# A change to a kernel

A Trainium2 kernel in raw Bass. Each change is traced through the code before it is run; then its result is given, and at the end why.

## The inputs

From the reference program:

~~~python
D_MODEL = 1024
BATCH = 1
SEQ = 512
DEPTH = 1
CTX_LEN = 256
GRID_W = 64
D_MIX = D_MODEL
RW_WIDTH = D_MIX // 2
RW_HEAD = 64
RW_HEADS = RW_WIDTH // RW_HEAD
DECAY_LORA = 64
AAA_LORA = 64
MLA_WIDTH = D_MIX - RW_WIDTH
MLA_HEADS = 8
QK_NOPE = 64
QK_ROPE = 32
QK_DIM = QK_NOPE + QK_ROPE
V_HEAD = MLA_WIDTH // MLA_HEADS
Q_LORA = 384
KV_LORA = 256
AXIS_DIM = QK_ROPE // 2
ROPE_THETA = 10000.0
Q_BLOCK = 128
NORM_EPS = 1e-6
LNX_EPS = 64e-5
ATTN_SCALE = QK_DIM ** -0.5
N_SHIFT = 3 * RW_WIDTH + 2 * DECAY_LORA + 2 * AAA_LORA
MLA_LAT = Q_LORA + KV_LORA + QK_ROPE
D_IN = N_SHIFT + RW_WIDTH + MLA_LAT + MLA_WIDTH
SPLITS = (N_SHIFT, N_SHIFT + RW_WIDTH, N_SHIFT + RW_WIDTH + MLA_LAT)
DEPTH_2 = 4
N_MIXERS = 3
HEAD_DIM = 64
MIX_WIDTH = D_MODEL
A_HEADS = 16
A_KV_HEADS = 4
A_GROUP = A_HEADS // A_KV_HEADS
A_IN = A_HEADS * HEAD_DIM + 2 * A_KV_HEADS * HEAD_DIM + MIX_WIDTH
B_HEADS = MIX_WIDTH // HEAD_DIM
WIN_H = 8
WIN_W = 16
C_HEADS = MIX_WIDTH // (2 * HEAD_DIM)
def setup_inputs(seed=0):
    out = dict(first_inputs(seed))
    for name, value in second_inputs(seed + 1).items():
        if name != "x":
            out[name + "_2"] = value
    return out
def setup_inputs(seed=0):
    import zlib
    import numpy as np
    out = dict(_drawn_inputs(seed))
    spreads = {}
    factors = {'ada_b': 3.98,
     'norm_g': 3.642,
     'rw_w2': 8.0,
     'rw_a0': 8.0,
     'rw_kk': 7.687,
     'rw_ka': 8.0,
     'rw_lnx_g': 8.0,
     'rw_lnx_b': 8.0,
     'mla_q_norm_g': 8.0,
     'mla_kv_norm_g': 8.0,
     'mla_w_uq': 4.961,
     'norm_g_2': 8.0,
     'ada_b_2': 7.901,
     'a_q_g_2': 8.0,
     'a_k_g_2': 8.0,
     'b_q_g_2': 8.0,
     'b_k_g_2': 8.0,
     'b_rpb_2': 8.0,
     'c_q_g_2': 8.0,
     'c_k_g_2': 8.0,
     'c_lam_q1_2': 64.0,
     'c_lam_k1_2': 64.0,
     'c_lam_q2_2': 7.788,
     'c_lam_k2_2': 22.007,
     'c_subln_g_2': 8.0}
    for name, (base, spread) in spreads.items():
        noise = np.random.default_rng([zlib.crc32(name.encode()), seed]).standard_normal(out[name].shape)
        drawn = base * np.exp(spread * noise) if base else spread * noise
        out[name] = jnp.asarray(drawn.astype(out[name].dtype))
    for name, factor in factors.items():
        out[name] = (out[name] * factor).astype(out[name].dtype)
    return out
~~~

## The kernel

This version passes the check below. Parts that the changes do not touch are left out, as marked.

~~~python
import math
from dataclasses import dataclass
from contextlib import ExitStack, contextmanager
import numpy as np
import concourse.bass as bass
from concourse import mybir
F32 = mybir.dt.float32
ALU = mybir.AluOpType
ACT = mybir.ActivationFunctionType
AX = mybir.AxisListType.X
P = 128
D = 1024
KT = D // P
SEQ, CTX = 512, 256
XT, CT = SEQ // P, CTX // P
NT = XT + CT
# ... lines 17 to 19 left out
WCOLS = 512
RW = 512
HEAD = 64
PAIRS = RW // P
CH = 64
XC, CC = SEQ // CH, CTX // CH
NC = XC + CC
N_SHIFT = 3 * RW + 256
SHIFT_TILES = N_SHIFT // P
Q_LORA, KV_LORA, QK_ROPE, QK_NOPE = 384, 256, 32, 64
# ... lines 30 to 33 left out
GAP = SEQ + 2
US = GAP + CTX
MLA_COL = N_SHIFT + RW
GM_COL = MLA_COL + Q_LORA + KV_LORA + QK_ROPE
PARAMS = [("c", 8), ("c_ctx", 8), ("c_2", 8), ("c_ctx_2", 8), ("ada_b", 24), ("norm_g", 8),
# ... lines 39 to 45 left out
LEVELS = [1, 2, 4, 8, 16, 32]
MASKS = ["up", "low", "up_i", "low_i"] + [f"up{m}" for m in LEVELS] + [f"low{m}" for m in LEVELS] + ["eye"]
# ... lines 48 to 64 left out
    inv = (10000.0 ** (-np.arange(0, axis, 2, dtype=np.float32) / np.float32(axis))).astype(np.float32)
# ... lines 66 to 74 left out
    both = np.stack([c, s]).reshape(2, NT, P, 4 * n)
# ... lines 76 to 82 left out
def col_of(c):
    return c * CH if c < XC else GAP + (c - XC) * CH
def wide(ap, axis, n):
    a = ap.unsqueeze(axis)
    shape = list(a.shape)
    shape[axis] = n
    return a.broadcast_to(shape)
QCOLS, KCOLS, SPAN = 16, 32, 48
# ... lines 91 to 96 left out
    def tick(self, n=1):
        self.count += n
        return self.sem, n
    def now(self):
        return self.sem, self.count
    def at(self, n):
        return self.sem, self.base + n
# ... lines 104 to 109 left out
        self.through = []
        self.chunks = []
# ... lines 112 to 128 left out
        src, rows, width = self.chunks[self.sent]
        for semaphore, count in self.through[self.sent - self.SLOTS]:
# ... lines 131 to 138 left out
        _, rows, width = self.chunks[n]
# ... lines 140 to 148 left out
        self.psum = self.stack.enter_context(nc.psum_tensor("psum", [P, 8 * 512], F32))
# ... lines 150 to 152 left out
    def counter(self, name):
        if name not in self.counters:
            self.counters[name] = Counter(self.stack.enter_context(self.nc.semaphore(name)))
        return self.counters[name]
    def bank(self, i, n=1):
        return self.psum[:, 512 * i:512 * (i + n)]
# ... lines 159 to 233 left out
    last = {}
# ... lines 235 to 243 left out
        last[v] = done
# ... lines 245 to 251 left out
def mod_operands(pr, dve, silu_w, pick, block, step, chunks=1):
# ... lines 253 to 259 left out
    at = 2 * (chunks - 1 - c)
# ... lines 261 to 269 left out
        last = pe.matmul(ps[:, n * f:n * f + n], rows[:, P * f:P * f + P], pick[:, :], start=True, stop=True)
# ... lines 271 to 277 left out
    multiplied, copied, turned, operands = (pr.counter(s) for s in (
        "mod_multiplied", "mod_copied", "mod_turned", "mod_operands"))
# ... lines 280 to 311 left out
            def columns(c):
                pe.wait_ge(*copied.at(c + 1))
                mod_columns(pe, sums(c), rows[:, c % 2, :], pick).then_inc(*turned.tick())
# ... lines 315 to 433 left out
def layer_in_stage(pr, layer, kind, ctx_out, q_t, k_t, v_s, z_s, follow=None):
# ... lines 435 to 441 left out
    seen = {}
# ... lines 443 to 445 left out
        seen[ck] = part + 1
# ... lines 447 to 455 left out
    HALF, KH = WCOLS // 2, KT // 2
# ... lines 457 to 473 left out
        at = 2 * WCOLS + (2 * NT * 64 if rope else 2 * 64)
# ... lines 475 to 487 left out
        left = flat[:, 0:9 * KH * P].rearrange("p (u x k n) -> p u x k n", u=3, x=3, k=KH)
# ... lines 489 to 581 left out
                    parts.tensor(pe, "first")
# ... lines 583 to 930 left out
    src = pr.x_aside.ap().rearrange("p (t n) -> p t n", t=NT)
    sync.dma_start(pr.X[:, :, :], src).then_inc(*pr.counter("x_back").tick(16))
def pair_units(pairs):
    units, groups = [], []
# ... lines 935 to 942 left out
        groups.append(dict(dst=pair["dst"], last=len(units) - 1, z=[t["z"] for t in tiles]))
    return units, groups
def pair_attention(pr, local, pairs, next_mod, spare=None, entry=None):
    (scored, maxed, exped, filled, taken_a, taken_v, summed, scaled, mixed, finished, operands) = (
        pr.counter(s) for s in (
            "at_scored", "at_maxed", "at_exped", "at_turned", "at_moved_a", "at_moved_v", "at_chained", "at_weighted",
            "at_mixed", "at_stored", "mod_operands"))
# ... lines 950 to 952 left out
    units, groups = pair_units(pairs)
# ... lines 954 to 969 left out
    inv = local("inv_total", [P, 4, 4])
# ... lines 971 to 1107 left out
                        last = pe.matmul(OUT[64 * m:64 * m + 64, unit["at"]:unit["at"] + CTX], unit["tiles"][0]["v"][m][kt],
                                         prob_t[:, x:x + 2, :].rearrange("p x q -> p (x q)"), start=(kt == 0), stop=(kt == 1))
# ... lines 1110 to 1296 left out
            parts.tensor(pe, "first")
# ... lines 1298 to 1321 left out
        pairs.append(dict(pair=j, tiles=tiles, dst=q_t[:, j, SEQ:TOK], shape=lambda x: x))
# ... lines 1323 to 1340 left out
        pairs.append(dict(pair=j, tiles=tiles, dst=dst,
                          shape=lambda x: x.rearrange("p (t r c) -> p t r c", t=XT, c=QCOLS)))
    return pairs
def window_attention(pr, local, entry, q_t, k_t, v_s, z_s):
    (scored, biased, maxed, exped, filled, emptied, summed, scaled, mixed, finished, operands) = (
        pr.counter(s) for s in (
            "at_scored", "at_weighted", "at_maxed", "at_exped", "at_turned", "at_moved_a", "at_chained",
            "at_combined", "at_mixed", "at_stored", "mod_operands"))
# ... lines 1349 to 1355 left out
    units, groups = [], []
# ... lines 1357 to 1359 left out
        groups.append(dict(dst=pair["dst"], shape=pair["shape"], last=len(units) - 1, z=[t["z"] for t in pair["tiles"]]))
    n = len(units)
    first_x = min(i for i, u in enumerate(units) if u["window"] is not None)
    SPARE, OUT = pr.bank(6), pr.bank(7)
# ... lines 1364 to 1381 left out
        return emptied.at(max((x for x in spare_users if x < at), default=0))
# ... lines 1383 to 1389 left out
    inv = local("inv_total", [P, 4, 2])
# ... lines 1391 to 1494 left out
        def take_turned(i):
            act.wait_ge(*filled.at(fills["probs", i]))
            if i >= 2:
                act.wait_ge(*mixed.at(i - 1))
            count = 2 * kts(i)
            both = pr.bank(2 * (i % 3), 2).rearrange("p (h x q) -> p h x q", h=2, q=64)
            dst, src = prob_t[:, i % 2, :, 0:count, :], both[:, :, 0:count, :]
            act.activation(dst, src, ACT.Copy).then_inc(*emptied.tick())
# ... lines 1503 to 1531 left out
    def vector(dve, part, beside_second=None):
# ... lines 1533 to 1555 left out
        def mix_values(x, at):
            cols, late = slice(at, at + WCOLS), window[:, 3 * KCOLS:3 * KCOLS + 2]
# ... lines 1558 to 1582 left out
    def gpsimd(pool):
        def mask_table(x):
# ... lines 1585 to 1590 left out
            for m in range(2):
                src = raw[:, m, ::-1, shift:shift + KCOLS][:, :, ::-1].rearrange("p r (x s c) -> p r x s c", x=2, s=2)
                dst = table(x)[:, m, :].rearrange("p (x r s c) -> p r x s c", x=2, r=8, s=2)
                mask = window[:, KCOLS * kind:KCOLS * kind + KCOLS].rearrange("p (x s c) -> p x s c", x=2, s=2)
                for half in range(2):
                    to = 1 - half if kind == 1 else half
# ... lines 1597 to 1615 left out
    def sync(sp, part):
        def load_tables(j):
            if j:
                sp.wait_ge(*masked.at(6 * j))
            for m in range(2):
                src = bass.AP(pr.rpb_wide, (2 * j + m) * 15 * QCOLS * SPAN,
# ... lines 1622 to 1648 left out
def out_homes(local, tiles, z_s, k_t, v_s):
# ... lines 1650 to 1654 left out
    left = flat(z_s)[:, 0:len(tiles) // 2 * 4 * KT // 2 * P].rearrange("p (g x k t) -> p g x k t", x=4, k=KT // 2, t=P)
# ... lines 1656 to 1659 left out
    right = [[values[:, 0:size]] + [keys[:, size * x:size * x + size] for x in range(3)],
             [None] + [second[:, size * x:size * x + size] for x in range(3)]]
    right = [[x if x is None else x.rearrange("p (k n) -> p k n", k=KT // 2) for x in chunk] for chunk in right]
    return left, right, terms.rearrange("p (x n) -> p x n", x=4)
def out_sevens(pr, tiles, m_t, homes):
# ... lines 1665 to 1667 left out
    left, right, terms = homes
    left = [left[:, place] for place in ((1, 0, 2) if len(tiles) == NT else (0, 1))]
    p1, u4, u3, u2 = (terms[:, x, :] for x in range(4))
    n, half_pairs = len(tiles), len(tiles) // 2
    KH, HALF = KT // 2, WCOLS // 2
# ... lines 1673 to 1684 left out
    def left_sums(dve, p):
        a11, a12, a21, a22 = block(p, 0, 0), block(p, 0, 1), block(p, 1, 0), block(p, 1, 1)
        done = 4 * left_order.index(p)
# ... lines 1688 to 1706 left out
    def seven_products(pe, c, p, w, beside=lambda at: None):
# ... lines 1708 to 1757 left out
def layer_out_stage(pr, m_t, z_s, k_t, v_s):
# ... lines 1759 to 1762 left out
    with pr.stage() as (block, local):
# ... lines 1764 to 1792 left out
        def _(dve):
            def gate_of(u):
                c, t = divmod(u, XT)
                cols = slice(WCOLS * c, WCOLS * c + WCOLS)
# ... lines 1797 to 1821 left out
        def _(sync):
            pr.weights.send(sync)
            for u in range(2 * XT):
                c, t = divmod(u, XT)
                cols = slice(WCOLS * c, WCOLS * c + WCOLS)
# ... lines 1827 to 1832 left out
def out_norm_stage(pr, tiles, m_t, bias_col, g_col, next_bank, columns=False, ctx_2=False):
# ... lines 1834 to 1846 left out
    with pr.stage() as (block, local):
# ... lines 1848 to 1946 left out
        def _(dve):
# ... lines 1948 to 1974 left out
            for c in range(2):
                for i, t in enumerate(tiles):
                    v = 0 if t < XT else 1
                    cols = slice(WCOLS * c, WCOLS * c + WCOLS)
# ... lines 1979 to 1999 left out
        def _(pool):
# ... lines 2001 to 2014 left out
            for c in range(2):
                for i, t in enumerate(tiles):
                    cols = slice(WCOLS * c, WCOLS * c + WCOLS)
# ... lines 2018 to 2057 left out
def late_turns(pr, tiles, o_s, z_s, m_t, head_norm, square):
    squared, summed, rooted, normed, gated, turned, moved = (pr.counter(s) for s in (
# ... lines 2060 to 2099 left out
def out_seven_stage(pr, tiles, m_t, z_s, k_t, v_s, bias_col, g_col, next_bank, columns=False, turns=None):
# ... lines 2101 to 2111 left out
    with pr.stage() as (block, local):
# ... lines 2113 to 2284 left out
        def _(pool):
# ... lines 2286 to 2290 left out
            def add(u):
                c, i = divmod(u, n)
                cols = slice(WCOLS * c, WCOLS * c + WCOLS)
# ... lines 2294 to 2342 left out
def first_block(pr):
    a = pr.args
    with ExitStack() as st:
# ... lines 2346 to 2358 left out
        at = 2 * NC * CH + NC * HEAD + XC * HEAD
        lnx = kept[:, at:at + 2 * PAIRS * HEAD].rearrange("p (i q f) -> p i q f", i=2, q=PAIRS)
        with ExitStack() as inner:
# ... lines 2362 to 2370 left out
            masks = ibuf("masks", [P, len(MASKS), CH])
# ... lines 2372 to 2383 left out
def shift_stage(pr, us, gate_s, masks, lora_w, ones, lnx, b):
# ... lines 2385 to 2394 left out
    KH, HALF, CHALF = KT // 2, SEQ // 2, CTX // 2
# ... lines 2396 to 2411 left out
        at = P * ((2 * q + row) % 4)
# ... lines 2413 to 2436 left out
    with pr.stage() as (block, local):
# ... lines 2438 to 2508 left out
        def _(pool):
# ... lines 2510 to 2527 left out
            src = pr.args["b_rpb_2"][0].rearrange("h r c -> (h r) c").rearrange("(p two) c -> p two c", two=2)
# ... lines 2529 to 2533 left out
            src = bass.AP(pr.rpb_pad, KCOLS, [[P, 240], [1, QCOLS], [1, SPAN]])
# ... lines 2535 to 2638 left out
        def _(sync):
# ... lines 2640 to 2642 left out
            sync.dma_start(masks[:, :, :], a["masks"]).then_inc(*loaded.tick(16))
# ... lines 2644 to 2681 left out
        at = 5 * big + small * i
        b[name] = work[:, at:at + small].rearrange("p (d c t) -> p d c t", d=2, c=XC)
    at = 0
# ... lines 2685 to 2694 left out
def rwkv_prepare_stage(pr, p, us, lora, ones, b, lnx, gate_s, mix_t, latent):
# ... lines 2696 to 2703 left out
    v_turned, projected, lat_squared, lat_rooted, normed, turned, moved, z_read, lat_chained = (pr.counter(n) for n in (
# ... lines 2705 to 2717 left out
    columns = {"q": Q_LORA, "kv": KV_LORA + QK_ROPE, "z": RW}
# ... lines 2719 to 2740 left out
    with pr.stage() as (block, local):
# ... lines 2742 to 2746 left out
        def _(act):
# ... lines 2748 to 2768 left out
            def take(x):
                kind, t = units[x]
                ps = lat_bank(x)
                act.wait_ge(*projected.at(x + 1))
                if kind == "z":
                    act.activation(latent["z" if p else "z_early"][t], ps, ACT.Copy, scale=0.5).then_inc(*z_read.tick())
                    if x and x - 1 in lat:
                        move(x - 1)
                    return
                w = width[kind]
                if kind == "kv":
                    act.activation(latent["kr"][:, t, :], ps[:, w:w + QK_ROPE], ACT.Copy)
                if x:
                    act.wait_ge(*lat_squared.at(x))
                if x >= 2:
                    act.wait_ge(*lat_rooted.at(x - 1))
                act.activation(b["lat_square"][:, 0:w], ps[:, 0:w], ACT.Square, accum_out=ss[:, x % 2, :])\
                    .then_inc(*lat_squared.tick())
                if x and x - 1 in lat:
                    move(x - 1)
                if x >= 2:
                    act.wait_ge(*turned.at(x - 1))
                act.wait_ge(*lat_rooted.at(x + 1))
                act.activation(rows[:, x % 2, 0:w], ps[:, 0:w], ACT.Copy, scale=root[:, x % 2, :]).then_inc(*normed.tick())
            def move(x):
# ... lines 2794 to 2796 left out
                act.wait_ge(*turned.at(x + 1))
# ... lines 2798 to 2803 left out
            if p == 0:
                act.activation(gate_rows[:, 0, :], pr.bank(7), ACT.Copy).then_inc(*mod_copied.tick())
            exponentials(0)
            if p == 0:
                act.wait_ge(*mod_multiplied.at(1))
                act.activation(gate_rows[:, 1, :], pr.bank(1), ACT.Copy).then_inc(*mod_copied.tick())
# ... lines 2810 to 2819 left out
        def _(pool):
# ... lines 2821 to 2824 left out
            if p:
                pool.wait_ge(*y_squared.at(1))
                pool.tensor_tensor(stat[:, 3, :], stat[:, 1, :], half[:, 0:XC], ALU.pow).then_inc(*y_rooted.tick())
# ... lines 2828 to 2836 left out
        def _(pe):
            def lora_part(d, j, ctx):
                s = slice(64 * j, 64 * j + 64)
                src = us(SHIFT_TILES - 2 + d)
# ... lines 2841 to 2871 left out
            def turn(x):
# ... lines 2873 to 2879 left out
                last.then_inc(*turned.tick())
# ... lines 2881 to 2947 left out
        def _(dve):
            steps = [0]
            def link(ins):
                steps[0] += 1
                ins.then_inc(*chained.tick())
# ... lines 2953 to 2988 left out
            for d in range(2):
# ... lines 2990 to 3015 left out
                dve.scalar_tensor_tensor(b["a_f"][:, d, :], kk[:, :], -1.0, ex[:, :], ALU.mult, ALU.mult)
                dve.tensor_tensor(b["b_f"][:, d, :], rate[:, :], dec[:, :], ALU.mult)
                dve.tensor_tensor(b["k_f"][:, d, :], kd[:, :], dec[:, :], ALU.mult).then_inc(*used.tick())
                dve.wait_ge(*used.at(d + 1))
                dve.wait_ge(*exps.at(d + 1))
                dve.tensor_tensor(b["r_f"][:, d, :], b["r_f"][:, d, :], r, ALU.mult)
# ... lines 3022 to 3031 left out
            else:
                g = PCOL["ada_b"] + 16
                dve.wait_ge(*mod_turned.at(2))
                dve.tensor_tensor(pr.modulation[:, 16:24, :], gate_sums.rearrange("p (f v) -> p f v", v=2),
                                  wide(pr.par[:, g:g + 8], 2, 2), ALU.add)
            dve.wait_ge(*v_turned.at(1))
            dve.tensor_copy(b["v_tok"][:, 0:XC, :], v_x_ps.rearrange("p (c i) -> p c i", i=HEAD))
            dve.tensor_copy(b["v_tok"][:, XC:NC, :], v_c_ps.rearrange("p (c i) -> p c i", i=HEAD))
# ... lines 3040 to 3046 left out
                sync.dma_start(latent["z"][p - 2], latent["z_early"][p - 2]).then_inc(*z_moved.tick(16))
            for _ in range(len(finished) + (1 if p == 0 else 0)):
                pr.weights.send_next(sync)
            if p >= 2:
                sync.wait_ge(*z_moved.at(16))
# ... lines 3052 to 3084 stand in the diff
    steps = [(li, m, bi) for li, m in enumerate(LEVELS[1:]) for bi in range(4)]
    final = len(LEVELS) - 2
    def segment(seg):
        return (0, XC) if seg == 0 else (XC, NC)
    orders = [order_of(0), order_of(1)]
    def nth(n, d):
        return 2 * n + d + 1
    with pr.stage() as (block, local):
        n_m = b["levels"]
        x_s = local("n_t", [P, 2, NC, CH])
        flat = x_s[:, :, :, :].rearrange("p d c t -> p (d c t)")
        state, u_s = (flat[:, 4 * HEAD * x:4 * HEAD * x + 4 * HEAD].rearrange("p (n d f) -> p n d f", n=2, d=2)
                      for x in range(2))
# ... lines 3098 to 3125 stand in the diff
                a, e = segment(seg)
                width = CH if half is None else CH // 2
                for c in range(a, e):
                    for h in range(2):
                        s = slice(64 * h, 64 * h + 64)
                        out = pr.bank(bank)[s, width * (c - a):width * (c - a) + width]
                        right = rhs[s, d, c, :]
                        if half is not None:
                            out = out.rearrange("p (b m) -> p b m", m=m)
                            right = right.rearrange("p (b two m) -> p b two m", two=2, m=m)[:, :, int(half), :]
                        last = pe.matmul(out, lhs[s, d, c, :], right, start=True, stop=True)
                return last
            def finish(i):
                li, m, bi = steps[i]
                d = batches[bi][0]
# ... lines 3141 to 3148 stand in the diff
                    pe.wait_ge(*masked.at(i - 3))
                    pe.wait_ge(*mirrored.at(i - 3))
                else:
                    pe.wait_ge(*levelled.at(i + 1))
# ... lines 3153 to 3160 stand in the diff
            finish(len(steps) - 1)
            def feature(x, n, d, s):
                at = col_of(orders[d][n])
                return x[s, d, at:at + CH]
            def chunk_of(x, n, d, s):
# ... lines 3166 to 3170 left out
            def to_w_from_values(n, d):
                if n == NC:
                    return
                for s in halves:
                    pe.matmul(scan_ps(W, d)[s], chunk_of(b["m_ak"], n, d, s), v_of(n, d, s), start=True, stop=False)
            def to_w_from_state(n, d):
# ... lines 3177 to 3180 left out
                for s in halves:
                    last = pe.matmul(scan_ps(W, d)[s], feature(b["a_f"], n, d, s), state_of(n, d, s), start=False, stop=True)
# ... lines 3183 to 3187 left out
                    pe.matmul(scan_ps(S, d)[s], chunk_of(b["k_tok"], n, d, s), v_of(n, d, s), start=True, stop=False)
            def to_u(n, d):
# ... lines 3190 to 3192 left out
                for s in halves:
                    last = pe.matmul(scan_ps(U, d)[s], chunk_of(b["inv_t"], n, d, s), w_s[s, d, :], start=True, stop=True)
                last.then_inc(*u_done.tick())
            def to_y_begun(n, d):
                if n < CC:
                    return
                if n > CC:
                    pe.wait_ge(*y_out.at(nth(n - 1 - CC, d)))
                for s in halves:
                    pe.matmul(scan_ps(Y, d)[s], feature(b["r_f"], n, d, s), state_of(n, d, s), start=True, stop=False)
                    pe.matmul(scan_ps(Y, d)[s], chunk_of(b["m_rk"], n, d, s), v_of(n, d, s), start=False, stop=False)
            def to_state(n, d):
                pe.wait_ge(*u_out.at(nth(n, d)))
                if n == NC - 1:
                    return
                for s in halves:
                    last = pe.matmul(scan_ps(S, d)[s], chunk_of(b["b_tok"], n, d, s), u_s[s, n % 2, d, :], start=False, stop=True)
                last.then_inc(*s_done.tick())
            def to_y(n, d):
                if n < CC:
                    return
# ... lines 3214 to 3221 stand in the diff
                if n < NC:
                    to_w_from_state(n, 0)
                    to_state_begun(n, 0)
                if n:
                    to_state(n - 1, 1)
                    to_y(n - 1, 1)
                    to_w_from_values(n, 1)
                if n < NC:
# ... lines 3230 to 3232 left out
                    to_state_begun(n, 1)
                    to_state(n, 0)
                    to_y(n, 0)
                    to_w_from_values(n + 1, 0)
                    to_u(n, 1)
# ... lines 3238 to 3263 stand in the diff
                t = blocks(b["inv_t"][:, d, a:e, :], m, 1 - d)
                products = step_ps(B + i % 2, e - a, CH // 2).rearrange("p c (b m) -> p c b m", m=m)
                dve.wait_ge(*p_done.at(i + 1))
                dve.tensor_tensor(t, t, products, ALU.add).then_inc(*added.tick())
                if li < final:
                    dve.wait_ge(*added.at(i + 1))
                    dve.transpose(b["inv"][:, d, a:e, :], b["inv_t"][:, d, a:e, :]).then_inc(*mirrored.tick())
# ... lines 3271 to 3273 left out
            def take_u(n, d):
                dve.wait_ge(*u_done.at(nth(n, d)))
                if n >= CC + 2:
                    dve.wait_ge(*y_done.at(nth(n - 2 - CC, d)))
                dve.tensor_copy(u_s[:, n % 2, d, :], scan_ps(U, d)).then_inc(*u_out.tick())
            def take_state(n, d):
                if n == NC - 1:
                    return
                dve.wait_ge(*s_done.at(nth(n, d)))
                if n >= CC + 1:
                    dve.wait_ge(*y_done.at(nth(n - 1 - CC, d)))
# ... lines 3285 to 3289 left out
            for n in range(NC + 1):
                if n < NC:
                    take_w(n, 0)
                if n:
                    take_state(n - 1, 1)
                if n < NC:
                    take_u(n, 0)
                    take_w(n, 1)
                    take_state(n, 0)
# ... lines 3299 to 3308 stand in the diff
                act.wait_ge(*x_done.at(i + 1))
                if i >= 4:
                    act.wait_ge(*p_done.at(i - 3))
                act.activation(x_s[:, d, a:e, :], step_ps(X + i % 2, e - a, CH), ACT.Copy).then_inc(*x_out.tick())
            for n in range(CC, NC):
                for d in range(2):
                    act.wait_ge(*y_done.at(nth(n - CC, d)))
                    act.activation(b["y"][:, d, orders[d][n], :], scan_ps(Y, d), ACT.Copy).then_inc(*y_out.tick())
        @block.gpsimd
        def _(pool):
# ... lines 3319 to 3339 stand in the diff
                pool.tensor_tensor(n_m[li % 2][:, d, a:e, :], b["m_ab_t"][:, d, a:e, :],
                                   wide(masks[:, MASKS.index(name), :], 1, e - a), ALU.mult).then_inc(*masked.tick())
            pool.wait_ge(*p_done.at(len(steps)))
            for n in range(NC - 1):
                for d in range(2):
# ... lines 3345 to 3366 left out
        pair_attention_stage(pr, pairs, next_mod=True, spare=kept)
def mla_heads_stage(pr, latent, q_t, k_t, v_s, mix_t, b, lnx, gate_s):
    (projected, taken_a, built, turned, moved_a, moved_v, chained) = (pr.counter(n) for n in (
        "pj_projected", "pj_taken_a", "pj_built", "pj_turned", "pj_moved_a",
        "pj_moved_v", "pj_chained"))
# ... lines 3372 to 3380 left out
    with pr.stage() as (block, local):
# ... lines 3382 to 3407 left out
        def _(pe):
            def turn(i):
                pe.wait_ge(*built.at(i + 1))
                pe.wait_ge(*taken_a.at(i + 1))
# ... lines 3412 to 3417 left out
                last.then_inc(*turned.tick())
            for i, (kind, t) in enumerate(units):
                if i in (0, XT):
                    w = pr.weights.get(pe)
                    src, kk = (cq_t, 3) if kind == "q" else (ckv_t, 2)
                if i >= 2:
                    pe.wait_ge(*taken_a.at(i - 1))
# ... lines 3425 to 3448 left out
        def _(act):
            def move(i):
                kind, t = units[i]
                act.wait_ge(*turned.at(i + 1))
# ... lines 3453 to 3456 left out
            for i, (kind, t) in enumerate(units):
                act.wait_ge(*projected.at(i + 1))
                if i >= 2:
                    act.wait_ge(*turned.at(i - 1))
# ... lines 3461 to 3471 left out
                last.then_inc(*taken_a.tick())
# ... lines 3473 to 3478 left out
        def _(dve):
            def move(i):
                kind, t = units[i]
                dve.wait_ge(*turned.at(i + 1))
# ... lines 3483 to 3486 left out
            def link(ins):
                chain[0] += 1
                ins.then_inc(*y_chained.tick())
# ... lines 3490 to 3506 left out
            for i, (kind, t) in enumerate(units):
                if i == XT:
                    dve.wait_ge(*kr_turned.at(1))
                dve.wait_ge(*taken_a.at(i + 1))
                if i >= 2:
                    dve.wait_ge(*turned.at(i - 1))
# ... lines 3513 to 3526 left out
                else:
                    dve.tensor_copy(rp, wide(kr[:, t, :], 1, MH)).then_inc(*built.tick())
# ... lines 3529 to 3539 left out
        def _(sync):
            sync.dma_start(rope[:, :, :, :], pr.args["rope32"]).then_inc(*rope_loaded.tick(16))
            sync.dma_start(pr.X[:, 0:XT, :], pr.args["x"].rearrange("(t p) n -> p t n", p=P)).then_inc(*x_again.tick(16))
# ... lines 3543 to 3555 left out
        pairs.append(dict(tiles=tiles_of(j, range(XT, NT), range(XT, NT)) + tiles_of(j + 1, range(XT, NT), range(XT, NT)),
                          dst=q_t[:, j:j + 2, SEQ:TOK], joined=True))
# ... lines 3558 to 3610 left out
def diff_attention(pr, local, entry, layer, units, o_s, z_s, m_t, head_norm):
    (scored, maxed, exped, filled, emptied, inverted, ratioed, combined, mixed, stored, operands) = (
        pr.counter(s) for s in (
            "at_scored", "at_maxed", "at_exped", "at_turned", "at_moved_a", "at_chained", "at_weighted", "at_combined",
            "at_mixed", "at_stored", "mod_operands"))
    squared, summed, rooted, gained, normed, pool_chained, gain_loaded = (pr.counter(s) for s in (
        "sub_squared", "sub_summed", "sub_rooted", "sub_gated", "sub_chained", "sub_pool_chained", "sub_loaded"))
    gated, turned = pr.counter("out_gated"), pr.counter("out_turned")
# ... lines 3619 to 3647 left out
    inv = local("inv_total", [P, 4, 2])
# ... lines 3649 to 3669 left out
    def tensor(pe, part):
# ... lines 3671 to 3690 left out
        def do_mix(i):
            if i:
                pe.wait_ge(*stored.at(i))
            for kt in range(kts(i)):
                if kt % 4 == 0:
                    pe.wait_ge(*emptied.at(fills["probs", i, kt // 4]))
# ... lines 3697 to 3708 left out
        def turn_tile(j):
# ... lines 3710 to 3713 left out
            last.then_inc(*turned.tick())
# ... lines 3715 to 3745 left out
    def scalar(act, part):
# ... lines 3747 to 3758 left out
        def take_turned(i, g):
            act.wait_ge(*filled.at(fills["probs", i, g]))
            if i >= 2:
                act.wait_ge(*mixed.at(i - 1))
            a, b = 4 * g, min(4 * g + 4, kts(i))
            act.activation(prob_t[:, i % 2, a:b, :], TURN[:, 0:P * (b - a)].rearrange("p (x q) -> p x q", q=P),
                           ACT.Copy).then_inc(*emptied.tick())
# ... lines 3766 to 3859 left out
    def gpsimd(pool):
# ... lines 3861 to 3874 left out
        def square_of(i):
# ... lines 3876 to 3879 left out
            done = o_s[:, order[x // 2], WCOLS * (x % 2):WCOLS * (x % 2) + WCOLS]
# ... lines 3881 to 3902 left out
        for i in range(n):
# ... lines 3904 to 3908 left out
            j, step = divmod(i - 12, 8)
# ... lines 3910 to 3926 left out
def build(nc, args, out):
    pr = Program(nc, args, out)
    a = args
    pr.X = pr.keep("x_tiles", [P, NT, D])
    pr.h_t = pr.keep("h_t", [P, KT, TOK])
    pr.par = pr.keep("params", [P, NPARAM])
    pr.eye = pr.keep("eye", [P, P])
    pr.silu_c = pr.keep("silu_c", [P, 32])
    pr.mu_self = pr.keep("mu_self", [P, SHIFT_TILES])
    pr.half_w0a0 = pr.keep("half_w0a0", [P, 16])
    pr.one_ka = pr.keep("one_ka", [P, 4])
    pr.ones = pr.keep("ones_column", [P, 2])
    pr.mod_sums = pr.keep("mod_sums", [P, 24, 2])
    pr.modulation = pr.keep("modulation", [P, 24, 2])
    pr.norm_scale = pr.keep("norm_scale", [P, 8, 2])
    pr.lam = pr.keep("lam", [P, 8])
    pr.rpb_pad = nc.dram_tensor("rpb_pad", [16 * 15 * P], F32)
    pr.x_aside = nc.dram_tensor("x_aside", [P, NT * D], F32)
    pr.rpb_wide = nc.dram_tensor("rpb_wide", [16 * 15 * QCOLS * SPAN], F32)
    pr.weights = Weights(pr)
# ... lines 3947 to 3961 left out
    at = 3 * RW
    w, a = x[..., at:at + 128], x[..., at + 128:at + 256]
    both = np.concatenate([w[..., 0:64], a[..., 0:64], w[..., 64:128], a[..., 64:128]], -1)
    return np.ascontiguousarray(np.concatenate([x[..., 0:at], both, x[..., N_SHIFT:]], -1))
def host_params(inputs):
# ... lines 3967 to 3972 left out
    cols = [np.asarray(sources[n]).reshape(-1, P).T for n, _ in PARAMS]
    return np.ascontiguousarray(np.concatenate(cols, axis=1))
# ... lines 3975 to 3978 left out
def kernel(**inputs):
# ... lines 3980 to 3991 left out
    args = {n: nc.dram_tensor(f"in_{n}_dram", a.shape, mybir.dt.from_np(a.dtype), kind="ExternalInput").ap()
# ... lines 3993 to 3997 left out
~~~

## The check

Each version is built for the chip and then run in the instruction-level simulator with its race detector on. The run must end, and the outputs must be finite and agree with the reference within bounds. A version can fail by a data race, a semaphore race, a deadlock, NaN or inf, wrong values, a read of memory that it has not written, or a refusal by the build. The simulator fills memory that was never written with NaN and refuses most reads of bytes that still belong to an earlier tile.

## Change 1, to the kernel above

~~~diff
--- before.py
+++ after.py
@@ -3052,33 +3052,30 @@
 def blocks(x, m, odd):
     return x.rearrange("p c (b two m) -> p c b two m", two=2, m=m)[:, :, :, int(odd), :]
 def rwkv_core_stage(pr, p, masks, b):
-    multiplied, taken_v, taken_a, begun, identity, levelled, begun_mirrored = (pr.counter(n) for n in (
-        "mm_multiplied", "mm_taken_v", "mm_taken_a", "iv_prepared", "mm_identity", "mm_levelled", "mm_mirrored"))
+    multiplied, turned, taken_v, taken_a, begun, identity, added_eye, levelled, begun_mirrored = (
+        pr.counter(n) for n in ("mm_multiplied", "mm_turned", "mm_taken_v", "mm_taken_a", "iv_prepared", "mm_identity",
+                                "mm_added_eye", "mm_levelled", "mm_mirrored"))
     masked, x_done, x_out, p_done, added, mirrored = (pr.counter(n) for n in (
         "iv_masked", "iv_x_done", "iv_x_out", "iv_p_done", "iv_added", "iv_mirrored"))
     w_done, w_out, u_done, u_out, s_done, s_out, y_done, y_out, cleared = (pr.counter(n) for n in (
         "sc_w_done", "sc_w_out", "sc_u_done", "sc_u_out", "sc_s_done", "sc_s_out", "sc_y_done", "sc_y_out",
         "sc_cleared"))
     s_decayed = pr.counter("sc_s_decayed")
-    jobs = []
-    for d in range(2):
-        up = "up" if d == 0 else "low"
-        for seg, chunks in enumerate((range(XC), range(XC, NC))):
-            jobs.append(("nt", d, chunks, b["b_f"], b["a_f"], up, b["m_ab_t"]))
-            jobs.append(("ak", d, chunks, b["k_f"], b["a_f"], up, b["m_ak"]))
-            if seg == 0:
-                jobs.append(("rb", d, chunks, b["b_f"], b["r_f"], up + "_i", b["m_rb"]))
-                jobs.append(("rk", d, chunks, b["k_f"], b["r_f"], up + "_i", b["m_rk"]))
-            jobs.append(("bt", d, chunks, b["b_f"], None, None, b["b_tok"]))
-            jobs.append(("kt", d, chunks, b["k_f"], None, None, b["k_tok"]))
-    v_jobs = [i for i, j in enumerate(jobs) if j[5] is not None]
-    a_jobs = [i for i, j in enumerate(jobs) if j[5] is None]
+    groups = [("b", 1, None), ("b", 0, 0), ("b", 0, 1), ("k", 1, None), ("k", 0, 0), ("k", 0, 1)]
+    v_order = [("nt", 1, 0), ("nt", 1, 1), ("nt", 0, 0), ("rb", 0, 0), ("nt", 0, 1), ("rb", 0, 1),
+               ("ak", 1, None), ("ak", 0, 0), ("rk", 0, 0), ("ak", 0, 1), ("rk", 0, 1)]
+    a_order = [("nt", 1, None), ("bt", 1, None), ("nt", 0, 0), ("bt", 0, 0), ("nt", 0, 1), ("bt", 0, 1),
+               ("kt", 1, None), ("kt", 0, 0), ("kt", 0, 1)]
     eye = masks[:, MASKS.index("eye"), :]
-    def done(i):
-        return taken_v.at(v_jobs.index(i) + 1) if i in v_jobs else taken_a.at(a_jobs.index(i) + 1)
-    def out(job):
-        chunks = job[2]
-        return job[6][:, job[1], chunks[0]:chunks[-1] + 1, :]
+    flat_x = pr.X[:, :, :].rearrange("p t n -> p (t n)")
+    def seen(g):
+        name, seg, d = groups[g]
+        v = [i for i, x in enumerate(v_order) if x[1] == seg and (d is None or x[2] == d)
+             and x[0] in (("nt", "rb") if name == "b" else ("ak", "rk"))]
+        a = [i for i, x in enumerate(a_order) if x[1] == seg and x[2] == d and x[0] in (("nt", "bt") if name == "b" else ("kt",))]
+        return taken_v.at(max(v) + 1), taken_a.at(max(a) + 1)
+    def first_bank_of(g):
+        return (0, 2, 5, 0, 2, 5)[g]
     def single(x, odd):
         return x.rearrange("p (s two) -> p s two", two=2)[:, :, int(odd)]
     batches = [(d, seg) for d in range(2) for seg in range(2)]
@@ -3098,28 +3095,55 @@
         w_s = flat[:, 8 * HEAD:10 * HEAD].rearrange("p (d f) -> p d f", d=2)
         decayed = flat[:, 10 * HEAD:12 * HEAD].rearrange("p (d f) -> p d f", d=2)
         halves = [slice(64 * h, 64 * h + 64) for h in range(2)]
-        def job_ps(i, job):
-            return pr.bank(i % 8)[:, 0:CH * len(job[2])].rearrange("p (c t) -> p c t", t=CH)
+        def pair_ps(g, x):
+            at = first_bank_of(g)
+            if groups[g][1]:
+                return pr.bank(at).rearrange("p (d c t) -> p d c t", d=2, t=CH)
+            return pr.bank(at, 2).rearrange("p (c x t) -> p c x t", x=2, t=CH)[:, :, x, :]
+        def turned_ps(g):
+            at = first_bank_of(g)
+            if groups[g][1]:
+                return pr.bank(at + 1).rearrange("p (d c t) -> p d c t", d=2, t=CH)
+            return pr.bank(at + 2).rearrange("p (c t) -> p c t", t=CH)
         def step_ps(i, n, width):
             return pr.bank(i)[:, 0:width * n].rearrange("p (c t) -> p c t", t=width)
         def scan_ps(i, d):
             return pr.bank(i + d)[:, 0:HEAD]
         W, S, Y, U = 0, 2, 4, 6
-        X, B = 6, 4
+        X, B = 0, 2
         @block.tensor
         def _(pe):
-            for i, job in enumerate(jobs):
-                name, d, chunks, left, right, _, _ = job
-                if i >= 8:
-                    pe.wait_ge(*done(i - 8))
-                for n, c in enumerate(chunks):
-                    cols = slice(col_of(c), col_of(c) + CH)
-                    for h in range(2):
-                        s = slice(64 * h, 64 * h + 64)
-                        rhs = pr.eye[s, s] if right is None else right[s, d, cols]
-                        last = pe.matmul(pr.bank(i % 8)[s, CH * n:CH * n + CH], left[s, d, cols], rhs,
-                                         start=True, stop=True)
+            def columns(c):
+                return slice(col_of(c), col_of(c) + CH)
+            def decayed_and_read(s, d, c):
+                at = d * US + col_of(c)
+                step = 2 * US + d * SEQ - d * US
+                return flat_x[s, at:at + 2 * step].rearrange("p (two x) -> p two x", two=2)[:, :, 0:CH]
+            def multiply(g):
+                name, seg, only = groups[g]
+                left = b["b_f"] if name == "b" else b["k_f"]
+                if g >= 3:
+                    for semaphore in seen(g - 3):
+                        pe.wait_ge(*semaphore)
+                a, e = segment(seg)
+                for d in range(2) if seg else (only,):
+                    for n, c in enumerate(range(a, e)):
+                        for s in halves:
+                            if seg:
+                                last = pe.matmul(pair_ps(g, 0)[s, d, n, :], left[s, d, columns(c)], b["a_f"][s, d, columns(c)],
+                                                 start=True, stop=True)
+                            else:
+                                to = pr.bank(first_bank_of(g), 2)[s, 2 * CH * n:2 * CH * n + 2 * CH]
+                                last = pe.matmul(to.rearrange("p (two t) -> p two t", two=2), left[s, d, columns(c)],
+                                                 decayed_and_read(s, d, c), start=True, stop=True)
+                        for h, s in enumerate(halves):
+                            o = halves[1 - h]
+                            to = turned_ps(g)[o, d, n, :] if seg else turned_ps(g)[o, n, :]
+                            beside = pe.matmul(to, left[s, d, columns(c)], pr.eye[s, s], start=True, stop=True)
                 last.then_inc(*multiplied.tick())
+                beside.then_inc(*turned.tick())
+            for g in range(len(groups)):
+                multiply(g)
             def products(bank, lhs, rhs, i, half=None):
                 li, m, bi = steps[i]
                 d, seg = batches[bi]
@@ -3141,8 +3165,9 @@
                 pe.wait_ge(*x_out.at(i + 1))
                 if i >= 2:
                     pe.wait_ge(*added.at(i - 1))
-                else:
-                    pe.wait_ge(*done(12 + i))
+                elif i == 0:
+                    for semaphore in seen(4):
+                        pe.wait_ge(*semaphore)
                 products(B + i % 2, x_s, b["inv_t"], i, half=1 - d).then_inc(*p_done.tick())
             for i, (li, m, bi) in enumerate(steps):
                 if li:
@@ -3153,8 +3178,9 @@
                     pe.wait_ge(*begun_mirrored.at(i + 1))
                 if i >= 2:
                     pe.wait_ge(*x_out.at(i - 1))
-                else:
-                    pe.wait_ge(*done(14 + i))
+                elif i == 0:
+                    for semaphore in seen(3):
+                        pe.wait_ge(*semaphore)
                 products(X + i % 2, n_m[li % 2], b["inv"], i).then_inc(*x_done.tick())
                 if i >= 1:
                     finish(i - 1)
@@ -3214,8 +3240,8 @@
                 for s in halves:
                     last = pe.matmul(scan_ps(Y, d)[s], chunk_of(b["m_rb"], n, d, s), u_s[s, n % 2, d, :], start=False, stop=True)
                 last.then_inc(*y_done.tick())
-            pe.wait_ge(*taken_v.at(len(v_jobs)))
-            pe.wait_ge(*taken_a.at(len(a_jobs)))
+            pe.wait_ge(*taken_v.at(len(v_order)))
+            pe.wait_ge(*taken_a.at(len(a_order)))
             for d in range(2):
                 to_w_from_values(0, d)
             for n in range(NC + 1):
@@ -3238,26 +3264,49 @@
                     to_y_begun(n, 1)
         @block.vector
         def _(dve):
-            for i in v_jobs:
-                job = jobs[i]
-                name, d, chunks = job[0:3]
-                mask = masks[:, MASKS.index(job[5]), :]
-                dve.wait_ge(*multiplied.at(i + 1))
-                dve.tensor_tensor(out(job), job_ps(i, job), wide(mask, 1, len(chunks)), ALU.mult).then_inc(*taken_v.tick())
-                if name == "nt":
-                    first = masks[:, MASKS.index(("up" if d == 0 else "low") + "1"), :]
-                    view = dict(two=2)
-                    src = out(job).rearrange("p c (s two) -> p c s two", **view)[:, :, :, 1 - d]
-                    t = b["inv_t"][:, d, chunks[0]:chunks[-1] + 1, :]
-                    t = t.rearrange("p c (s two) -> p c s two", **view)[:, :, :, 1 - d]
-                    dve.wait_ge(*taken_v.at(v_jobs.index(i) + 1))
-                    dve.tensor_tensor(t, src, wide(single(first, 1 - d), 1, len(chunks)), ALU.mult).then_inc(*begun.tick())
-                    dve.wait_ge(*begun.now())
-                    dve.tensor_tensor(t, t, wide(single(eye, 1 - d), 1, len(chunks)), ALU.add).then_inc(*begun.tick())
-                    dve.wait_ge(*begun.now())
-                    dve.wait_ge(*identity.at(d + 1))
-                    a, e = chunks[0], chunks[-1] + 1
-                    dve.transpose(b["inv"][:, d, a:e, :], b["inv_t"][:, d, a:e, :]).then_inc(*begun_mirrored.tick())
+            def begin(seg, d):
+                a, e = segment(seg)
+                g = 0 if seg else 1 + d
+                src = pair_ps(g, 0)[:, d] if seg else pair_ps(g, 0)
+                cols = dict(two=2)
+                src = src.rearrange("p c (s two) -> p c s two", **cols)[:, :, :, 1 - d]
+                t = b["inv_t"][:, d, a:e, :].rearrange("p c (s two) -> p c s two", **cols)[:, :, :, 1 - d]
+                first = masks[:, MASKS.index(("up1", "low1")[d]), :]
+                dve.wait_ge(*multiplied.at(g + 1))
+                ins = dve.tensor_tensor(t, src, wide(single(first, 1 - d), 1, e - a), ALU.mult)
+                ins.then_inc(*taken_v.tick())
+            def mirror_begun(i):
+                d, seg = batches[i]
+                a, e = segment(seg)
+                dve.wait_ge(*added_eye.at(i + 1))
+                dve.wait_ge(*identity.at(d + 1))
+                dve.transpose(b["inv"][:, d, a:e, :], b["inv_t"][:, d, a:e, :]).then_inc(*begun_mirrored.tick())
+            def take(name, d):
+                g = (1 if name == "rb" else 4) + d
+                mask = masks[:, MASKS.index(("up", "low")[d] + ("" if name == "ak" else "_i")), :]
+                dve.wait_ge(*multiplied.at(g + 1))
+                if name == "rb":
+                    dve.wait_ge(*taken_a.at(a_order.index(("nt", 0, d)) + 1))
+                dve.tensor_tensor(b["m_" + name][:, d, 0:XC, :], pair_ps(g, 0 if name == "ak" else 1), wide(mask, 1, XC),
+                                  ALU.mult).then_inc(*taken_v.tick())
+            def take_context():
+                x = MASKS.index("up")
+                dve.wait_ge(*multiplied.at(4))
+                dve.tensor_tensor(b["m_ak"][:, :, XC:NC, :], pair_ps(3, 0), wide(masks[:, x:x + 2, :], 2, CC), ALU.mult)\
+                    .then_inc(*taken_v.tick())
+            for d in range(2):
+                begin(1, d)
+            for d in range(2):
+                begin(0, d)
+                take("rb", d)
+            mirror_begun(0)
+            mirror_begun(1)
+            take_context()
+            mirror_begun(2)
+            mirror_begun(3)
+            for d in range(2):
+                take("ak", d)
+                take("rk", d)
             for i, (li, m, bi) in enumerate(steps):
                 d, seg = batches[bi]
                 a, e = segment(seg)
@@ -3299,10 +3348,25 @@
                     take_u(n, 1)
         @block.scalar
         def _(act):
-            for i in a_jobs:
-                job = jobs[i]
-                act.wait_ge(*multiplied.at(i + 1))
-                act.activation(out(job), job_ps(i, job), ACT.Copy).then_inc(*taken_a.tick())
+            def take_n(g):
+                _, seg, d = groups[g]
+                act.wait_ge(*multiplied.at(g + 1))
+                act.wait_ge(*taken_v.at(v_order.index(("nt", seg, 1 if seg else d)) + 1))
+                out = b["m_ab_t"][:, :, XC:NC, :] if seg else b["m_ab_t"][:, d, 0:XC, :]
+                act.activation(out, pair_ps(g, 0), ACT.Copy).then_inc(*taken_a.tick())
+            def take_turned(g):
+                name, seg, d = groups[g]
+                out = b[name + "_tok"]
+                out = out[:, :, XC:NC, :] if seg else out[:, d, 0:XC, :]
+                act.wait_ge(*turned.at(g + 1))
+                for h, s in enumerate(halves):
+                    last = act.activation(out[s], turned_ps(g)[halves[1 - h]], ACT.Copy)
+                last.then_inc(*taken_a.tick())
+            for g in range(3):
+                take_n(g)
+                take_turned(g)
+            for g in range(3, 6):
+                take_turned(g)
             for i, (li, m, bi) in enumerate(steps):
                 d, seg = batches[bi]
                 a, e = segment(seg)
@@ -3319,21 +3383,23 @@
             for d in range(2):
                 t = b["inv_t"][:, d, :, :].rearrange("p c (s two) -> p c s two", two=2)[:, :, :, d]
                 pool.tensor_copy(t, wide(single(eye, d), 1, NC)).then_inc(*identity.tick())
-            for i in v_jobs:
-                job = jobs[i]
-                if job[0] == "nt":
-                    name = ("up" if job[1] == 0 else "low") + str(LEVELS[1])
-                    pool.wait_ge(*taken_v.at(v_jobs.index(i) + 1))
-                    a, e = job[2][0], job[2][-1] + 1
-                    pool.tensor_tensor(b["levels"][0][:, job[1], a:e, :], out(job),
-                                       wide(masks[:, MASKS.index(name), :], 1, e - a), ALU.mult).then_inc(*levelled.tick())
+            for i, (d, seg) in enumerate(batches):
+                a, e = segment(seg)
+                t = b["inv_t"][:, d, a:e, :].rearrange("p c (s two) -> p c s two", two=2)[:, :, :, 1 - d]
+                pool.wait_ge(*taken_v.at(v_order.index(("nt", seg, d)) + 1))
+                pool.tensor_tensor(t, t, wide(single(eye, 1 - d), 1, e - a), ALU.add).then_inc(*added_eye.tick())
+                pool.wait_ge(*taken_a.at(a_order.index(("nt", seg, None if seg else d)) + 1))
+                name = ("up" if d == 0 else "low") + str(LEVELS[1])
+                pool.tensor_tensor(b["levels"][0][:, d, a:e, :], b["m_ab_t"][:, d, a:e, :],
+                                   wide(masks[:, MASKS.index(name), :], 1, e - a), ALU.mult).then_inc(*levelled.tick())
             for li, m, bi in steps:
                 if li == 0:
                     continue
                 d, seg = batches[bi]
                 a, e = segment(seg)
                 if li == 1 and bi == 0:
-                    pool.wait_ge(*multiplied.at(len(jobs)))
+                    pool.wait_ge(*turned.at(3))
+                    pool.wait_ge(*multiplied.at(3))
                 if li >= 2:
                     pool.wait_ge(*x_done.at(4 * (li - 2) + bi + 1))
                 name = ("up" if d == 0 else "low") + str(m)
~~~

### Trace

1. Inventory of the diff, in order.
 - Counters: `mm_turned` and `mm_added_eye` are new; the `jobs` table becomes `groups`, `v_order`, `a_order`, `seen`, `first_bank_of`.
 - `flat_x` is a flat view of `pr.X`, 6·1024 = 6144 columns.
 - PSUM: `pair_ps`, `turned_ps` replace `job_ps`; `X, B` go from 6, 4 to 0, 2.
 - Tensor: `multiply(g)` with merged a/r products and transposes into the opposite half; new start waits for steps 0 and 1; the scan waits use the new list lengths.
 - Vector: `begin`, `mirror_begun`, `take`, `take_context`.
 - Scalar: `take_n`, `take_turned`.
 - GpSimd: adds the eye, levels from `m_ab_t`, and waits `turned.at(3)`, `multiplied.at(3)`.

2. Do the lists match the order of the ticks? Vector issues begin(1,0), begin(1,1), begin(0,0), rb0, begin(0,1), rb1, context ak, ak0, rk0, ak1, rk1. That is 11 ticks in exactly the order of `v_order`. Scalar issues n, turned for g = 0, 1, 2, then turned for 3, 4, 5: 9 ticks, as in `a_order`. So seen(0) = (2, 2), seen(1) = (4, 4), seen(2) = (6, 6), seen(3) = (7, 7), seen(4) = (9, 8). The numbering holds.

3. Banks of the groups. g0 and g3 use pair bank 0 and turned bank 1; g1 and g4 use 2–3 and 4; g2 and g5 use 5–6 and 7. Context pair: 2·4·64 = 512 columns, one bank. Sequence pair: 8 chunks·128 = 1024 columns, two banks, each matmul 128 columns and so inside one bank. Reuse is held by `for semaphore in seen(g - 3)`. `last.then_inc(*multiplied.tick())` fires while the last transposes still run, but those write the turned bank, which only `turned` releases.

4. Can Vector and Scalar meet in one PSUM bank, which the Trainium skill's PSUM page makes an error even for two reads? On bank 0, `take_n(0)` waits taken_v 2, after both `begin(1, d)`. On banks 2–3, `take_n(1)` waits taken_v 3, and rb0 waits taken_a 3, which is that same `take_n(1)`. On 5–6 the values are 5 and 5. In the k groups Scalar reads only banks 1, 4, 7 and Vector only 0, 2–3, 5–6. No pair meets.

5. Transposes: `turned_ps(g)[o, ...]` takes left at rows s and writes partitions of the other half; `act.activation(out[s], turned_ps(g)[halves[1 - h]], ACT.Copy)` moves them back. Starts are 0 and 64, legal tile positions. The two row tiles write different quadrants of a bank, which does not collide. Each matmul has start and stop and its own columns, so clearing bits harms nothing. Every group starts and ends its own products, so no partial sum is lost.

6. The merged operand. For d = 0: at = col, step = 1540, second block at 1540 + col. For d = 1: at = 770 + col, step = 1282, second block at 2052 + col. That equals a_f as [2, 770] at 0 and r_f as [2, 512] at 1540. The farthest end is 770 + 448 + 2564 = 3782 < 6144. Whether `a_f` and `r_f` really lie there in `pr.X` is decided in omitted lines; the shapes agree with their use. `x` = 0 gives nt/ak and `x` = 1 gives rb/rk, as `take` reads them.

7. Values. `m_ab_t` is no longer masked by up. Its printed readers are `levels[0]` and the later `n_m` products, each multiplied by an `up{m}`/`low{m}` mask. `begin` multiplies by up1/low1 directly, and the eye is then added to the same columns. Context masks: `masks[:, x:x + 2, :]` is up, low, matching d = 0, 1. The result is unchanged if the level masks lie within the triangle, as their names say.

8. Handoffs of `inv_t`. Vector writes parity 1-d, then GpSimd waits taken_v 3, 1, 5, 2 for batches 0..3 and adds. `mirror_begun(i)` waits added_eye i+1 and identity d+1. GpSimd's identity copy touches parity d only. The steps wait `begun_mirrored.at(i + 1)`, so TensorE sees both parts; `levelled` follows the same batch order and waits taken_a 3, 1, 5, 1.

9. Deadlock? rb0 needs take_n(1), which needs begin(0,0), issued earlier. rb1 needs taken_a 5, take_n(2), after begin(0,1). mirror_begun(1) needs GpSimd past taken_a 3, and mirror_begun(3) needs it past taken_a 5; both are met already. Context needs group 3, which needs (2, 2). ak1 needs group 5, which needs (6, 6). No cycle.

10. Step banks. Step 0 and 1 products go to banks 0 and 1, both freed by seen(3) at i = 0; the `finish` banks 2 and 3 are freed by seen(4) at i = 0. Group 5's banks 5–7 stay untouched by the steps. The dropped `done` wait at i = 1 is covered since TensorE issues in order. Later steps keep x_out i-1 and added i-1.

11. Steps into scan, the moved hazard. W at 0, 1 now follows X: finish(19) waits x_out 20, so Scalar has read both banks. S at 2, 3 now follows B: finish(19) only waits added 18, so Vector may still be reading steps 18 and 19 from banks 2 and 3. Does `to_state_begun(0, 0)` come too soon? `to_w_from_state(0, 0)` precedes it, and must have a cleared state; the counter `cleared` exists for that. The lines that clear are omitted. The printed Scalar code leaves no place between its steps and its scan. A clear on Vector after its steps would place every `added` read before it. This cannot be settled from the printed lines, and no failure follows from them.

12. GpSimd's second level. The wait shrinks from all jobs to groups 0–2, which covers every read of `b_f`. If `levels[1]` overlays `b_f` (1540 columns per partition for 1536), this is exact; its home is in omitted lines. `levels[0]` was already written amid running products before, so it overlays no live operand.

13. Operand rules: GpSimd touches SBUF only; Vector has one PSUM input per instruction; Scalar's PSUM reads spanning two banks have a counterpart in `take_turned` of the window code. Two extra semaphores; the total cannot be formed.

14. Weighing. Counters, banks and handoffs all close. The riskiest new access is S in banks 2–3 after the last adds, closed only if the first scan wait comes from Vector behind those adds. Next come the layout assumed by `decayed_and_read` and the shortened `levels[1]` wait. No printed line yields a fault, so the forecast is a pass, with a data race as the main alternative.

Verdict before the run: it passes the check (chance of passing: 73 in 100).

### Result

The version passed the check. It also gave the right result on a Trainium2 chip.

## Why change 1 passed

A near version failed with a data race:

~~~text
PsumBankConflict: PSUM bank conflict (core 0): Activation READ(psum) and the earlier DVE READ(psum) both use PSUM bank 0, partitions 0-31, and nothing orders them: the earlier instruction is DVE instruction #212 and engine Activation is only synchronized with DVE instructions through #210.
Prior Instruction I-2772 : DVE TensorTensor wait:S[mm_multiplied]>=1 out=[dt.float32@rwkv_work_set+5888:[[9728, 128], [2, 128]]] in=[dt.float32@psum_set+256:[[4096, 128], [2, 128]], dt.float32@masks_set+640:[[1088, 128], [0, 4], [2, 32]]] op=AluOpType.mult  update:S[mm_taken_v]++1
[cut]
~~~

From that version to this one:

~~~diff
--- before.py
+++ after.py
@@ -3286,4 +3286,6 @@
                 mask = masks[:, MASKS.index(("up", "low")[d] + ("" if name == "ak" else "_i")), :]
                 dve.wait_ge(*multiplied.at(g + 1))
+                if name == "rb":
+                    dve.wait_ge(*taken_a.at(a_order.index(("nt", 0, d)) + 1))
                 dve.tensor_tensor(b["m_" + name][:, d, 0:XC, :], pair_ps(g, 0 if name == "ak" else 1), wide(mask, 1, XC),
                                   ALU.mult).then_inc(*taken_v.tick())
@@ -3350,4 +3352,5 @@
                 _, seg, d = groups[g]
                 act.wait_ge(*multiplied.at(g + 1))
+                act.wait_ge(*taken_v.at(v_order.index(("nt", seg, 1 if seg else d)) + 1))
                 out = b["m_ab_t"][:, :, XC:NC, :] if seg else b["m_ab_t"][:, d, 0:XC, :]
                 act.activation(out, pair_ps(g, 0), ACT.Copy).then_inc(*taken_a.tick())
~~~

After the change one PSUM bank feeds two engines. In group 0, `begin(1, d)` on Vector and `take_n(0)` on Scalar both read `pair_ps(0, 0)`, which is bank 0, and both wait for `mm_multiplied` to reach 1, which does not order one against the other. The rule comes from the message and the Trainium skill's PSUM page alike: two engines on one bank and quadrant must be ordered, even when both only read.

The near version lacked that order. Its DVE operand starts at column 256 with the mask at 640, which is 10·64 and so `low1`: this is `begin(1, 1)`. The message is cut before the Activation instruction, but the read is `take_n(0)`: Scalar's only other reads of bank 0 in this stage's printed code are in the steps, which wait for `x_done` and so come after `seen(3)`. In the passing version `take_n` has `act.wait_ge(*taken_v.at(v_order.index(("nt", seg, 1 if seg else d)) + 1))`. For group 0 that waits for value 2, after both `begin(1, d)`.

The other added line makes rb wait for `taken_a`, 3 for d = 0 and 5 for d = 1. It orders the rb read after `take_n` on banks 2–3 and 5–6. No run shows a version that lacks only this line (not run). Of Vector's reads `take_n` waits only for `begin`, so without this line rb could read those banks beside Scalar.

The trace in hindsight. The forecast was right. Step 4 decided it: it gives the waits 2, 3 and 3, 5 and 5 that separate Vector and Scalar on banks 0, 2–3 and 5–6, and all of them recount correctly. 

Step 14 ranked banks 2–3 in the scan as the riskiest access; the near run failed on bank 0, which step 4 had closed. Steps 6, 11 and 12 leaned on omitted lines, and step 12's remark on `levels[0]` is an inference. The passing check shows that the layout, the handover of banks 2–3 to the scan and the second-level wait hold under its race detector; it does not show which omitted lines order them.

To carry over. When a change lets two engines read one PSUM bank after the same TensorE semaphore, check that a wait orders the two reads in each group, and that a later read of that bank by the first engine waits for the second.
